# A change to a kernel

A Trainium2 kernel in raw Bass. Each change is traced through the code before it is run; then its result is given, and at the end why.

## The inputs

From the reference program:

~~~python
D_MODEL = 1024
BATCH = 1
SEQ = 512
DEPTH = 1
GRID_W = 64
CTX_LEN = 256
EPS = 1e-6
N_MOD = 6
HG_HEADS = 8
HG_DK = 128
HG_DV = 128
HG_WIDTH = HG_HEADS * HG_DK
HG_CHUNK = 32
CONV_WIDTH = D_MODEL
CONV_K = 3
N_HEADS = 16
N_KV_HEADS = 4
HEAD_DIM = 64
GQA_GROUP = N_HEADS // N_KV_HEADS
ATTN_WIDTH = N_HEADS * HEAD_DIM
KV_WIDTH = N_KV_HEADS * HEAD_DIM
Q_BLOCK = 128
ROPE_THETA = 10000.0
ATTN_SCALE = HEAD_DIM ** -0.5
N_BRANCHES = 3
IN_SPLITS = (HG_WIDTH,) * 5 + (CONV_WIDTH,) * 3 + (ATTN_WIDTH, KV_WIDTH, KV_WIDTH) + (D_MODEL,) * N_BRANCHES
IN_WIDTH = 5 * HG_WIDTH + 3 * CONV_WIDTH + ATTN_WIDTH + 2 * KV_WIDTH + N_BRANCHES * D_MODEL
N_EXPERTS = 16
EXPERT_FF = 1024
CAPACITY_FACTOR = 2
DEPTH_2 = 2
N_MIXERS = 2
N_LAYERS_A = (DEPTH_2 + 1) // 2
N_LAYERS_B = DEPTH_2 // 2
MLA_HEADS = 8
QK_NOPE = 128
QK_ROPE = 64
V_DIM = 128
Q_LORA = 384
KV_LORA = 256
SWA_HEADS = 16
SWA_KV_HEADS = 4
SWA_HEAD_DIM = 64
WINDOW = 128
D_FF = 4 * D_MODEL
BLOCK_Q = 128
def setup_inputs(seed=0):
    out = dict(first_inputs(seed))
    for name, value in second_inputs(seed + 1).items():
        if name != "x":
            out[name + "_2"] = value
    return out
def setup_inputs(seed=0):
    import zlib
    import numpy as np
    out = dict(_drawn_inputs(seed))
    spreads = {}
    factors = {'ctx': 6.885,
     'c_ctx': 2.835,
     'norm2_g': 2.966,
     'hg_norm_g': 4.711,
     'q_norm_g': 8.0,
     'k_norm_g': 8.0,
     'g_mix_2': 6.463,
     'mla_g_q_2': 8.0,
     'mla_g_kv_2': 8.0,
     'swa_b_qkv_2': 8.0,
     'swa_sinks_2': 145.909,
     'swa_b_o_2': 31.294}
    for name, (base, spread) in spreads.items():
        noise = np.random.default_rng([zlib.crc32(name.encode()), seed]).standard_normal(out[name].shape)
        drawn = base * np.exp(spread * noise) if base else spread * noise
        out[name] = jnp.asarray(drawn.astype(out[name].dtype))
    for name, factor in factors.items():
        out[name] = (out[name] * factor).astype(out[name].dtype)
    return out
~~~

## The kernel

This version passes the check below. Parts that the changes do not touch are left out, as marked.

~~~python
import numpy as np
import concourse.bass as bass
from concourse import mybir
from contextlib import ExitStack
P = 128
D = 1024
KT = D // P
T = 512
TC = 256
TA = T + TC
NT, NC_, NA = T // P, TC // P, TA // P
HG = 8
GRID_W = 64
EPS = 1e-6
NE, CAP, FF = 16, 64, 1024
NPAIR = NE // 2
LEVELS = (64, 32, 16, 8, 4, 2, 1)
NL = len(LEVELS)
SLOTS, WIDE = 4, 8
UNIT = 2048
# ... lines 21 to 23 left out
DFF = 4 * D
FT = DFF // P
# ... lines 26 to 43 left out
U_QKV = U_HG + 4 + (HG - 2) * HGU + 4
U_MERGE = U_QKV + 6
U_OUT = U_MERGE + 24
U_EXP = U_OUT + 4
# ... lines 48 to 50 left out
U_MWO = U_MUKV + 2
U_FF = (U_MWO + 4, U_MWO + 4 + 32 + 10)
U_SQKV = U_MWO + 4 + 32
U_SWO = U_SQKV + 6
N_UNITS = U_FF[1] + 32
N_STREAM = U_MD + (N_UNITS - U_MD + SLOTS - 1) // SLOTS * SLOTS
assert (U_MD - U_EXP) % WIDE == 0 and (U_MD - U_EXP) % SLOTS == 0
G_X = 0
G_ADA = G_X + 2 * KT
G_HG = G_ADA + 12
HGG = 18
G_QKV = G_HG + 10 + (HG - 2) * HGG + 10
G_MERGE = G_QKV + 14
G_OUT = G_MERGE + 48
G_H2T = G_OUT + KT
G_MD = G_H2T + 8
G_MUQ = G_MD + 6
# ... lines 68 to 77 stand in the diff
    ctx = ExitStack()
    with ctx:
        def sb(name, shape, dt=fp32):
            return ctx.enter_context(nc.sbuf_tensor(name, shape, dt))
        def sem(name):
            return ctx.enter_context(nc.semaphore(name))
        ring = [sb(f"ring{s}", [P, UNIT]) for s in range(SLOTS)]
        xT = sb("xT", [P, KT, T])
        hT = sb("hT", [P, KT, T])
        C = sb("C", [P, N_CST])
        V = sb("V", [P, N_VEC])
        cs = sb("cs", [P, KT, 32])
        mod = sb("mod", [P, 48])
        modc = sb("modc", [P, 16])
        mod2 = sb("mod2", [P, 96])
        gsc = sb("gsc", [P, 7, KT])
# ... lines 94 to 97 left out
        arena = sb("arena", [P, arena_n])
        PS = ctx.enter_context(nc.psum_tensor("PS", [P, 8, 512], fp32))
        def area(at, *shape):
            n = int(np.prod(shape))
            assert at + n <= arena_n, (at + n, arena_n)
            v = arena[:, at:at + n]
            names = "abcd"[:len(shape)]
            if len(shape) == 1:
                return v
            return v.rearrange(f"p ({' '.join(names)}) -> p {' '.join(names)}",
                               **{k: s for k, s in zip(names[1:], shape[1:])})
        def slot(u):
            j = u - U_EXP
            if 0 <= j < U_MD - U_EXP and j % WIDE >= SLOTS:
                return j % WIDE
            return u % SLOTS
        def arrival(u):
# ... lines 115 to 117 left out
            before = sum(1 for s in range(slot(u), U_EXP, SLOTS))
            if j < U_MD - U_EXP:
                return j // WIDE + 1 + (before if slot(u) < SLOTS else 0)
            return before + (U_MD - U_EXP) // WIDE + (u - U_MD) // SLOTS + 1
        ring += [area(arena_n - (WIDE - s) * UNIT, UNIT) for s in range(SLOTS, WIDE)]
        ident = C[:, C_ID:C_ID + P]
        ones = C[:, C_ONE:C_ONE + P]
        w_loaded = [sem(f"w_loaded{s}") for s in range(WIDE)]
        w_used = sem("w_used")
        mm_done = sem("mm_done")
        evac_done = sem("evac_done")
        pt_used = sem("pt_used")
        in_const, in_vec, in_x, in_cst2, in_acst, in_iota = (sem(n) for n in
            ("in_const", "in_vec", "in_x", "in_cst2", "in_acst", "in_iota"))
        vec_t, vec_ok, cs_ok, ada_sel = (sem(n) for n in ("vec_t", "vec_ok", "cs_ok", "ada_sel"))
        mods_ok = sem("mods_ok")
        n_sq, n_ss, n_r, n_h, n_mod = (sem(n) for n in ("n_sq", "n_ss", "n_r", "n_h", "n_mod"))
        x_ok = sem("x_ok")
        def unit_wait(pe, su, per=0):
            pe.wait_ge(w_loaded[slot(su)], 16 * arrival(su) + 16 * per)
        def apart(act):
            nc.scalar.activation(st8[0:1, 30:31], st8[0:1, 31:32], ACT.Copy)
            act.drain()
        def first(eng, s):
            eng.drain().then_inc(s, 1)
        pend = [0]
        def mm(out_, lhsT, rhs, start, stop_, done=None, **kw):
            ins = nc.tensor.matmul(out_, lhsT, rhs, start=start, stop=stop_, **kw)
            if done is not None:
                ins.then_inc(done, 1)
            elif pend[0]:
                ins.then_inc(w_used, pend[0])
                pend[0] = 0
        def flush(pe):
            if pend[0]:
                pe.drain().then_inc(w_used, pend[0])
                pend[0] = 0
        def bank_wait(pe, g, first_free=2):
            if isinstance(g, int) and g < 2:
                return
            pe.wait_ge(evac_done, g - 1)
        def gemm(pe, g, gp, su, per, tiles, rhs, kt=KT, ncol=T, units=None, cols=512, waits=True, ready=None):
            kpu = UNIT // cols
            for n, c0 in enumerate(tiles):
                bank = (gp + n) % 2
                bank_wait(pe, g + n)
                for k in range(kt):
                    if n == 0 and k % kpu == 0 and waits:
                        unit_wait(pe, su + k // kpu, per)
                    if n == 0 and ready is not None:
                        pe.wait_ge(n_mod, ready + k + 1)
                    w = ring[slot(su + k // kpu)][:, :].rearrange("p (k n) -> p k n", n=cols)
                    mm(PS[:, bank, 0:ncol], w[:, k % kpu, c0:c0 + P], rhs[:, k, 0:ncol],
                       k == 0, k == kt - 1, mm_done if k == kt - 1 else None)
        def gemm_tok(pe, g, gp, su, tok, toks, c0, ncol, kt=KT, cols=512):
            kpu = UNIT // cols
            bank = gp % 2
            bank_wait(pe, g)
            for m, t0 in enumerate(toks):
                for k in range(kt):
                    w = ring[slot(su + k // kpu)][:, :].rearrange("p (k n) -> p k n", n=cols)
                    last = k == kt - 1 and m == len(toks) - 1
                    mm(PS[:, bank, m * ncol:(m + 1) * ncol], tok[:, k, t0:t0 + P],
                       w[:, k % kpu, c0:c0 + ncol], k == 0, k == kt - 1, mm_done if last else None)
        def evac(act, g, gp, dst, n=T, func=ACT.Copy, w=None, **kw):
            act.wait_ge(mm_done, g + 1)
# ... lines 184 to 186 left out
            nc.scalar.activation(dst, src, func, **kw).then_inc(evac_done, 1)
        def norm_pe(pe, use, sq, kt=KT, n=T):
            for k in range(kt):
                pe.wait_ge(n_sq, NSQ[use] + k + 1)
                mm(PS[:, 7, 0:n], ones, sq[:, k, 0:n], k == 0, k == kt - 1, n_ss if k == kt - 1 else None)
        def norm_act(act, use, src, sq, kt=KT, n=T, ready=None):
            if ready is not None:
                act.wait_ge(*ready)
            for k in range(kt):
                nc.scalar.activation(sq[:, k, 0:n], src[:, k, 0:n], ACT.Square).then_inc(n_sq, 1)
            act.wait_ge(n_ss, use + 1)
            if use > 0:
                act.wait_ge(n_h, NH[use])
# ... lines 200 to 203 left out
        def norm_dve(v, use, src, dst, g=None, kt=KT, n=T):
            v.wait_ge(n_r, use + 1)
            v.drain()
            for k in range(kt):
# ... lines 208 to 210 left out
                else:
                    nc.vector.scalar_tensor_tensor(dst[:, k, 0:n], src[:, k, 0:n], g(k), rstd[:, 0:n],
                                                   ALU.mult, ALU.mult).then_inc(n_h, 1)
        def norm_shift(act, use, dst, row, sh, n=T):
            for k in range(KT):
                act.wait_ge(n_h, NH[use] + k + 1)
                nc.scalar.activation(dst[:, k, 0:n], dst[:, k, 0:n], ACT.Identity,
                                     scale=gsc[:, row, k:k + 1], bias=sh[:, k:k + 1]).then_inc(n_mod, 1)
# ... lines 219 to 221 left out
        NM = {use: KT * i for i, use in enumerate((1, 0, 2, 4, 7, 8, 9))}
        epsb = st8[:, 31:32]
        HC = area(0, KT, TC)
# ... lines 225 to 255 left out
        h_l, h_km, h_x, h_e, h_kout, h_w, h_d, h_wl = (sem(n) for n in
            ("h_l", "h_km", "h_x", "h_e", "h_kout", "h_w", "h_d", "h_wl"))
        h_T, h_kT, h_A, h_afree, h_at, h_st, h_S, h_conv = (sem(n) for n in
            ("h_T", "h_kT", "h_A", "h_afree", "h_at", "h_st", "h_S", "h_conv"))
        h_o, h_sq, h_ss, h_r, h_out = (sem(n) for n in ("h_o", "h_sq", "h_ss", "h_r", "h_out"))
        h_sl, h_sm, h_sg = (sem(n) for n in ("h_sl", "h_sm", "h_sg"))
# ... lines 262 to 264 left out
        def start_pe(pe):
# ... lines 266 to 271 left out
            for k in range(KT):
# ... lines 273 to 277 left out
                ins.then_inc(mm_done, 1)
            for k in range(KT):
# ... lines 280 to 284 left out
                ins.then_inc(mm_done, 1)
# ... lines 286 to 288 left out
            def select(i, c):
                pe.wait_ge(evac_done, G_ADA + 2 * i + c + 1)
# ... lines 291 to 294 left out
            for part in range(3):
                with pe.Fori(2 * part, 2 * part + 2) as i:
                    for c in range(2):
                        g = G_ADA + 2 * i + c
                        pe.wait_ge(evac_done, g - 1)
                        for k in range(KT):
                            q = k % 4
                            if k % 4 == 0:
                                unit_wait(pe, U_ADA + 2 * c + k // 4, i)
# ... lines 304 to 306 left out
                            if k == KT - 1:
                                ins.then_inc(mm_done, 1)
# ... lines 309 to 317 left out
        def start_act(act):
            act.wait_ge(vec_t, 3)
            nc.scalar.activation(V[:, :], PS[:, 6, 0:N_VEC], ACT.Copy).then_inc(vec_ok, 1)
# ... lines 321 to 330 left out
            for part in range(3):
                with act.Fori(2 * part, 2 * part + 2) as i:
                    for c in range(2):
                        g = G_ADA + 2 * i + c
                        act.wait_ge(mm_done, g + 1)
                        act.wait_ge(ada_sel, 2 * i + 1)
                        nc.scalar.activation(arow[:, c, :], PS[:, (G_ADA + c) % 2, :], ACT.Copy)\
                            .then_inc(evac_done, 1)
# ... lines 339 to 364 left out
        def first_products(pe, h, u, per, ready=None):
# ... lines 366 to 369 left out
        def second_products(pe, h, u, per):
            g = head_group(h)
            gemm(pe, g + 5, G_HG + 5, u + 2, per, (128, 256), hT, waits=False)
            bank = (G_HG + 7) % 2
            bank_wait(pe, g + 7)
            for d in range(2):
                for k in range(KT):
                    w = ring[slot(u + 2 + k // 4)]
                    c0 = (k % 4) * 512 + 128 + 128 * d
# ... lines 379 to 386 left out
        def ada_products(pe, h, u, per, c):
            g = head_group(h + 1) + 10 + ADA_V[c]
            bank_wait(pe, g)
            for k in range(KT):
                q, su = k % 4, u + 2 * c + k // 4
                if k % 4 == 0:
                    unit_wait(pe, su, per)
# ... lines 394 to 403 left out
        def ada_evac(act, h, par, n):
# ... lines 405 to 409 left out
            act.wait_ge(mm_done, head_group(h + 1) + 10 + n + 1)
            nc.scalar.activation(dst, PS[:, (G_HG + n) % 2, 0:w], ACT.Copy).then_inc(evac_done, 1)
# ... lines 412 to 440 left out
        def out_pe(pe, h, par, before=None, between=None):
# ... lines 442 to 476 left out
        def hgrn_pe(pe):
# ... lines 478 to 481 left out
            pe.wait_ge(n_mod, NM[0] + KT)
# ... lines 483 to 490 left out
        def evac_first(act, h, par, n):
# ... lines 492 to 495 left out
            act.wait_ge(mm_done, g + n + 1)
            nc.scalar.activation(dst, PS[:, (G_HG + n) % 2, :], ACT.Copy).then_inc(evac_done, 1)
        def evac_second(act, h, par, n):
            g = head_group(h) + 5
            act.wait_ge(mm_done, g + n + 1)
# ... lines 501 to 509 left out
            nc.scalar.activation(dst, src, ACT.Copy).then_inc(evac_done, 1)
# ... lines 511 to 591 left out
        h_gm = sem("h_gm")
# ... lines 593 to 603 left out
        def conv_dve(v, h):
            v.wait_ge(evac_done, head_group(h) + 5)
# ... lines 606 to 617 left out
            nc.vector.tensor_tensor(dst, p7, p5, ALU.mult).then_inc(h_conv, 1)
        def prep_dve(v, h, par, d):
# ... lines 620 to 624 left out
            nc.vector.tensor_tensor(hk[:, d, :], htmp, z, ALU.subtract).then_inc(h_km, 1)
# ... lines 626 to 634 left out
            nc.vector.tensor_tensor(t3, hT_[:, d, :].unsqueeze(2).broadcast_to([P, NA, P]), x3,
                                    ALU.subtract).then_inc(h_x, 1)
            v.wait_ge(h_e, n + 1)
            nc.vector.tensor_tensor(hKo[:, d, :], hKo[:, d, :], hk[:, d, :], ALU.mult)
            nc.vector.tensor_tensor(hQ[:, d, :], hQ[:, d, :], hq[:, par, :], ALU.mult).then_inc(h_kout, 1)
        def level_views(lv):
            L = LEVELS[lv]
            X = hX[:, 0:T].rearrange("p (n a l) -> p n a l", a=2, l=L)
            W = hW[:, lv, :].rearrange("p (n a l) -> p n a l", a=2, l=L)
            return L, X, W
        def levels_dve(v, h, par, d):
            def factors(lv):
                L, X, W = level_views(lv)
                mid = X[:, :, 1, 0:1].broadcast_to([P, T // (2 * L), L])
                nc.vector.tensor_tensor(W[:, :, 0, :], mid, X[:, :, 0, :], ALU.subtract)
                nc.vector.tensor_tensor(W[:, :, 1, :], X[:, :, 1, :], mid, ALU.subtract).then_inc(h_d, 1)
            def roles(lv):
                L, X, W = level_views(lv)
# ... lines 653 to 665 left out
        def scores_dve(v, h, d):
            for i in range(NT):
# ... lines 668 to 670 left out
                nc.vector.tensor_tensor(hM, PS[:, b0:b0 + 2, :].rearrange("p a b -> p (a b)"),
                                        hmask[:, d, :], ALU.mult).then_inc(h_afree, 1)
# ... lines 673 to 687 left out
        def head_dve(v, h, par, more, ada=False):
            v.wait_ge(h_sl, h + 1)
            nc.vector.scalar_tensor_tensor(hsq, hg[:, par, :], 0.0, hsq, ALU.min, ALU.subtract).then_inc(h_sm, 1)
            v.wait_ge(h_sg, h + 1)
            nc.vector.tensor_tensor(hg[:, par, :], hg[:, par, :], hsq, ALU.mult).then_inc(h_gm, 1)
# ... lines 693 to 702 left out
            if ada:
                v.wait_ge(evac_done, head_group(h + 1) + 10 + 8)
# ... lines 705 to 711 left out
            nc.vector.tensor_tensor(dst, ho, hg[:, par, :], ALU.mult).then_inc(h_out, 1)
        def hgrn_dve(v):
# ... lines 714 to 717 left out
            v.wait_ge(evac_done, G_HG + 10)
# ... lines 719 to 741 left out
        q_sq, q_ss, q_r, q_n, q_rot, q_done, kp_ok = (sem(n) for n in
            ("q_sq", "q_ss", "q_r", "q_n", "q_rot", "q_done", "kp_ok"))
        def qkv_pe(pe):
            pe.wait_ge(h_out, HG + 1)
            for j in range(14):
                g, su = G_QKV + j, U_QKV + 2 * min(j // 4, 2)
                if j < 10:
                    gemm(pe, g, g, su, 0, ((j % 4) * P,), hT)
                elif j == 10:
                    bank_wait(pe, g)
                    for t in range(2):
                        for k in range(KT):
                            w = ring[slot(su + k // 4)]
                            c0 = (k % 4) * 512 + P * t
                            mm(PS[:, g % 2, t * TC:(t + 1) * TC], w[:, c0:c0 + P], HC[:, k, :],
                               k == 0, k == KT - 1, mm_done if t == 1 and k == KT - 1 else None)
                else:
                    tok, t0 = (hT, (j - 11) * 2 * P) if j < 13 else (HC, 0)
# ... lines 760 to 797 left out
        def rotate_dve(v, x, rot, tmp, cos, sin, done):
# ... lines 799 to 801 left out
            nc.vector.tensor_tensor(x, x, tmp, ALU.add).then_inc(done, 1)
        def qkv_dve(v):
# ... lines 804 to 806 left out
            for n in range(NI):
                v.wait_ge(q_r, n + 1)
                gn = V_QN if n < 8 else V_KN
                nc.vector.scalar_tensor_tensor(items[n], items[n], V[:, gn:gn + 1], qk_r[:, n % 2, :],
                                               ALU.mult, ALU.mult).then_inc(q_n, 1)
# ... lines 812 to 824 left out
        def attention(name, E, keys, loads, score, value, store, scale, Pb, PT, bias=None, sink=None,
                      depth=2):
            a_ld, a_s, a_m, a_e, a_p, a_t, a_te, a_pv, a_oe = (sem(f"{name}_{x}") for x in
# ... lines 828 to 869 left out
            def act_(act):
# ... lines 871 to 873 left out
                with act.Fori(0, 4) as it:
                    def transposed(b):
# ... lines 876 to 880 left out
                        nc.scalar.activation(PT[:, e % 2, 0:nk, qb * P:(qb + 1) * P],
                                             TB[b % tdepth][:, 0:nk * P].rearrange("p (a b) -> p a b", b=P),
                                             ACT.Copy).then_inc(a_te, 1)
# ... lines 884 to 895 left out
                    for b in range(NB):
# ... lines 897 to 907 left out
                        done = b - lag - 1
# ... lines 909 to 913 left out
            def dve_(v):
                with v.Fori(0, 4) as it:
                    def maximum(b):
                        n = NB * it + b
                        w = keys(b % NT)[1] * P
                        S = S2[b % depth]
# ... lines 920 to 929 left out
                        else:
                            nc.vector.tensor_scalar(col(NEGMAX, b), col(MAX, b), -scale, nsink(it, b // NT),
                                                    ALU.mult, ALU.min).then_inc(a_m, 1)
                    def normalise(b):
# ... lines 934 to 940 left out
                        nc.vector.tensor_scalar(Pb[:, b % depth, 0:w], Pb[:, b % depth, 0:w], col(RECIP, b),
                                                None, ALU.mult).then_inc(a_p, 1)
# ... lines 943 to 949 left out
        def tile_of(a, i):
            return a[:, bass.ds(i, 1), :].rearrange("p a b -> p (a b)")
# ... lines 952 to 970 left out
        y_ok = sem("y_ok")
# ... lines 972 to 990 left out
        def merge_dve(v):
            v.drain().then_inc(pt_used, 2)
            with v.Fori(0, 2) as n:
                for b in range(3):
                    for t in range(4):
                        v.drain()
                        v.wait_ge(evac_done, G_MERGE + 24 * n + 8 * b + 4 + t + 1)
# ... lines 998 to 1020 left out
        def residual_dve(v, g, r, gate):
            for j in range(KT):
                v.wait_ge(evac_done, g + j + 1)
                nc.vector.scalar_tensor_tensor(xT[:, j, :], pt[:, (r + j) % 2, :], gate(j), xT[:, j, :],
                                               ALU.mult, ALU.add).then_inc(pt_used, 1)
# ... lines 1026 to 1048 left out
        in_router, r_lg, r_mx, r_ex, r_aff, r_affT, r_top, r_tt, r_blk, r_row, r_ok = (sem(n) for n in
            ("in_router", "r_lg", "r_mx", "r_ex", "r_aff", "r_affT", "r_top", "r_tt", "r_blk", "r_row", "r_ok"))
        e_g, e_xs, e_gu, e_sg, e_hid, e_T, e_hT, e_dn, e_ys, e_cb, e_acc = (sem(n) for n in
            ("e_g", "e_xs", "e_gu", "e_sg", "e_hid", "e_T", "e_hT", "e_dn", "e_ys", "e_cb", "e_acc"))
        def route_pe(pe):
            pe.wait_ge(in_router, 16)
            for m in range(NT):
                for k in range(KT):
                    if m == 0:
                        pe.wait_ge(n_mod, NM[2] + k + 1)
# ... lines 1059 to 1061 left out
            for i in range(8):
# ... lines 1063 to 1068 left out
                ins.then_inc(mm_done, 1)
# ... lines 1070 to 1091 left out
        def route_dve(v):
            v.wait_ge(r_lg, 1)
            nc.vector.tensor_reduce(mx4, PS[:, 6, 0:NT * NE].rearrange("p (m e) -> p m e", e=NE),
                                    AX.X, ALU.max, negate=True).then_inc(r_mx, 1)
# ... lines 1096 to 1104 left out
            for r in range(CAP // 8):
                cur, nxt, top = affT[0:NE, r % 2, :], affT[0:NE, 1 - r % 2, :], vals[0:NE, 8 * r:8 * r + 8]
# ... lines 1107 to 1115 left out
            nc.vector.tensor_tensor(blk[0:NE, :, :], idxf[0:NE, :].unsqueeze(1).broadcast_to([NE, NE, CAP]),
                                    C[0:NE, C_ID:C_ID + NE].unsqueeze(2).broadcast_to([NE, NE, CAP]),
                                    ALU.mult).then_inc(r_blk, 1)
# ... lines 1119 to 1133 left out
        def pair_product(pe, p, j, x_, bank, done):
            for kg in range(2):
                for e in range(2):
                    unit_wait(pe, U_EXP + 4 * j + 2 * kg + e, 3 * p)
# ... lines 1138 to 1150 left out
        def combine_pe(pe, p, half):
            pe.wait_ge(e_ys, 2 * p + half + 2)
# ... lines 1153 to 1175 left out
        def experts_pe(pe):
            pe.wait_ge(r_ok, 1)
            pe.wait_ge(evac_done, G_H2T + 8)
# ... lines 1179 to 1186 left out
        def pair_act(act, p, after):
# ... lines 1188 to 1192 left out
            nc.scalar.activation(hidT.rearrange("p a b -> p (a b)"), two, ACT.Copy).then_inc(e_hT, 1)
            for c in range(2):
# ... lines 1195 to 1197 left out
                nc.scalar.activation(ys[:, c * 512:(c + 1) * 512], PS[:, c, :], ACT.Copy,
                                     scale=wsel[:, bass.ds(p, 1)]).then_inc(e_ys, 1)
                if c == 0 and after:
                    act.wait_ge(e_g, p + 2)
                    nc.scalar.activation(xs.rearrange("p a b -> p (a b)"), two, ACT.Copy).then_inc(e_xs, 1)
        def experts_act(act):
# ... lines 1204 to 1206 left out
            nc.scalar.activation(xs.rearrange("p a b -> p (a b)"),
                                 PS[:, 4:6, :].rearrange("p a b -> p (a b)"), ACT.Copy).then_inc(e_xs, 1)
# ... lines 1209 to 1217 left out
        def pair_dve(v, p, before):
            v.drain()
            for c in range(2):
                v.wait_ge(e_gu, 4 * p + 2 * c + 2)
                v.wait_ge(e_sg, 2 * p + c + 1)
                nc.vector.tensor_tensor(hid[:, c * 512:(c + 1) * 512], sg[:, c, :], PS[:, 2 * c + 1, :],
                                        ALU.mult).then_inc(e_hid, 1)
# ... lines 1225 to 1257 left out
        in_pos, t_ang, t_cs, r2_rot, r2_done, krp_ok = (sem(n) for n in
            ("in_pos", "t_ang", "t_cs", "r2_rot", "r2_done", "krp_ok"))
        def angles_dve(v):
# ... lines 1261 to 1270 left out
            nc.vector.tensor_scalar(a, a, C[:, C_INV:C_INV + 1], None, ALU.mult)
            for i, (shift, turn) in enumerate(((np.pi / 2, 0.25), (0.0, 0.0))):
                t = cs2[:, i, :]
                v.drain()
                nc.vector.tensor_scalar(w, a, 1.0 / two_pi, turn, ALU.mult, ALU.add)
                v.drain()
                nc.vector.tensor_scalar(w, w, magic, None, ALU.add)
                v.drain()
                nc.vector.tensor_scalar(w, w, magic, None, ALU.subtract)
                v.drain()
                nc.vector.scalar_tensor_tensor(t, w, -c1, a, ALU.mult, ALU.add)
                v.drain()
                nc.vector.scalar_tensor_tensor(t, w, -c2, t, ALU.mult, ALU.add)
                v.drain()
                nc.vector.scalar_tensor_tensor(t, w, -c3, t, ALU.mult, ALU.add)
                v.drain()
                nc.vector.tensor_scalar(t, t, float(shift), 3.1415925, ALU.add, ALU.min)
# ... lines 1288 to 1293 left out
        def mla_pe(pe):
            gemm(pe, G_MD, G_MD, U_MD, 0, (0, 128, 256, 384), hT, ready=NM[4])
            pend[0] += 2
            gemm(pe, G_MD + 4, G_MD + 4, U_MD + 2, 0, (0, 128), hT)
            pend[0] += 2
            flush(pe)
# ... lines 1300 to 1302 left out
            for c in range(3):
                gemm(pe, G_MUQ + 4 * c, G_MUQ, U_MUQ + c, 0, (0, 128, 256, 384), cq, kt=QT)
                pend[0] += 1
            pe.wait_ge(n_h, NH[7])
            gemm(pe, G_MUKV, G_MUKV, U_MUKV, 0, range(0, D, P), ckv, kt=KVT, cols=1024)
            pend[0] += 1
            unit_wait(pe, U_MUKV + 1)
# ... lines 1310 to 1313 left out
            pend[0] += 1
            flush(pe)
# ... lines 1316 to 1335 left out
        def mla_dve(v):
# ... lines 1337 to 1346 left out
            for e in range(2):
                half = slice(64 * e, 64 * e + 64)
                nc.vector.tensor_copy(krp[half, e, :], kr[half, :])
            v.drain().then_inc(krp_ok, 1)
        def mla_score(pe, it, e, qb, S):
            w = (qb + 1) * P
            q = slice(qb * P, (qb + 1) * P)
            nc.tensor.matmul(S[:, 0:w], qs2[:, e, q], tile_of(kn, 2 * it + e)[:, 0:w], start=True, stop=False)
            return nc.tensor.matmul(S[:, 0:w], qs2[:, 2, q], krp[:, e, 0:w], start=False, stop=True)
        def mla_bias(it, e, qb, S):
            d = S[:, qb * P:(qb + 1) * P]
            nc.vector.tensor_tensor(d, d, C[:, C_CAUS:C_CAUS + P], ALU.add)
        def mla_value(pe, it, e):
            for t in range(NT):
                ins = nc.tensor.matmul(PS[:, 6 + e, t * P:T], vs2[:, e, t, :], PT2[:, e, t, t * P:T],
                                       start=t == 0, stop=t == NT - 1)
            return ins
        mla_att_pe, mla_att_act, mla_att_dve, mla_oe = attention(
            "mla", 2, lambda qb: (0, qb + 1),
            lambda it: [(qs2[:, 0, :], tile_of(qn, 2 * it)), (qs2[:, 1, :], tile_of(qn, 2 * it + 1)),
                        (qs2[:, 2, :], tile_of(qr, it)),
                        (vs2[:, 0, :, :], vt[:, :, bass.ds(256 * it, P)]),
# ... lines 1369 to 1423 stand in the diff
        bvs = area(15360, 256)
        snk = area(15616, 2, 16)
        kl2 = area(22016, 2, T)
        in_swa, v_ok = sem("in_swa"), sem("v_ok")
        def swa_qkv_pe(pe):
            for j in range(12):
                g, su = G_SQKV + j, U_SQKV + 2 * min(j // 4, 2)
                if j < 10:
                    gemm(pe, g, g, su, 0, ((j % 4) * P,), hT, ready=NM[8] if j == 0 else None)
                else:
                    t0 = (j - 10) * 2 * P
                    gemm_tok(pe, g, g, su, hT, (t0, t0 + P), 256, 256)
                if j in (3, 7, 11):
                    pend[0] += 2
            flush(pe)
        def swa_qkv_act(act):
            for j in range(12):
                g = G_SQKV + j
# ... lines 1442 to 1446 left out
        def swa_qkv_dve(v):
            nc.vector.memset(KP2[:, :, :, :], 0.0)
            v.drain()
            v.wait_ge(evac_done, G_SQKV + 10)
# ... lines 1451 to 1455 left out
            nc.vector.tensor_scalar(snk[:, 1, :], snk[:, 0, :], -1.0, None, ALU.mult)
            v.wait_ge(evac_done, G_SQKV + 12)
            nc.vector.tensor_tensor(VK2[:, :, :], VK2[:, :, :], bvs.unsqueeze(1).broadcast_to([P, NT, 256]),
                                    ALU.add)
# ... lines 1460 to 1464 left out
        def swa_score(pe, it, e, qb, S):
            k0, nk = swa_keys(qb)
            kp = KP2[:, bass.ds(it, 1), e % 2, :].rearrange("p a b -> p (a b)")
            return nc.tensor.matmul(S[:, 0:nk * P], qs3[:, e // 2, qb * P:(qb + 1) * P],
                                    kp[:, k0 * P:(k0 + nk) * P], start=True, stop=True)
        def swa_bias(it, e, qb, S):
            nk = swa_keys(qb)[1]
            s = S[:, 0:nk * P]
            nc.vector.scalar_tensor_tensor(s, C[:, C_DIST + (2 - nk) * P:C_DIST + 2 * P],
                                           C[:, bass.ds(C_SLOPE + 4 * it + e, 1)], s, ALU.mult, ALU.add)
# ... lines 1475 to 1482 left out
        def nsink(it, e):
            return snk[:, 1, bass.ds(4 * it + e, 1)]
        swa_att_pe, swa_att_act, swa_att_dve, swa_oe = attention(
            "swa", 4, swa_keys,
            lambda it: [(qs3[:, 0, :], tile_of(qn, 2 * it)), (qs3[:, 1, :], tile_of(qn, 2 * it + 1)),
                        (vs3, VK2[:, :, bass.ds(64 * it, 64)]), (sink4, snk[:, 0, bass.ds(4 * it, 4)])],
            swa_score, swa_value, lambda it, e: tile_of(qn, 2 * it + e // 2), 0.125, Pb2, PT2,
            bias=swa_bias, sink=lambda e: sink4[:, e:e + 1], depth=4)
        xf = area(0, KT, T)
        otok = area(4096, NT, D)
        out_done = sem("out_done")
        def end_pe(pe):
            norm_pe(pe, 10, hT)
            pe.wait_ge(n_h, NH[11])
            for i in range(8):
                g = G_FIN + i
# ... lines 1499 to 1503 left out
                ins.then_inc(mm_done, 1)
        def end_act(act):
            norm_act(act, 10, xT, hT, ready=(x_ok, 6))
            for i in range(8):
                g = G_FIN + i
                evac(act, g, g, otok[:, i // 2, (i % 2) * 512:(i % 2 + 1) * 512])
        def end_dve(v):
            norm_dve(v, 10, xT, xf, lambda k: V[:, V_GF + k:V_GF + k + 1])
        block = ctx.enter_context(nc.Block())
        @block.sync
        def _(sp):
            def load(u, used, base=0):
                if used is not None:
                    sp.wait_ge(w_used, base + used)
                src = stream[bass.ds(base + u, 1), :, :].rearrange("a p n -> (a p) n")
                sp.dma_start(ring[slot(u)][:, :], src).then_inc(w_loaded[slot(u)], 16)
            def turns(first_, last, width):
                n = (last - first_) // width
                with sp.Fori(0, n) as turn:
# ... lines 1523 to 1535 left out
            for m in range(NT):
                sp.wait_ge(evac_done, G_FIN + 2 * m + 2)
# ... lines 1538 to 1540 left out
        def _(pool):
            pool.dma_start(C[:, :], cst).then_inc(in_const, 16)
            pool.dma_start(v_rows, vecs).then_inc(in_vec, 16)
            pool.wait_ge(evac_done, G_X + 2 * KT)
# ... lines 1545 to 1587 left out
        def _(act):
# ... lines 1589 to 1598 left out
            norm_act(act, 2, xT, hT, ready=(x_ok, 1))
# ... lines 1600 to 1603 left out
            norm_act(act, 3, xT, hT, ready=(x_ok, 2))
            norm_act(act, 4, xT, hT, ready=(n_h, NH[4]))
            norm_shift(act, 4, hT, 3, mod2[:, 0:8])
# ... lines 1607 to 1609 left out
            norm_act(act, 7, xT, hT, ready=(x_ok, 3))
            norm_shift(act, 7, hT, 5, mod2[:, 24:32])
            ff_act(act, 0)
            norm_act(act, 8, xT, hT, ready=(x_ok, 4))
            norm_shift(act, 8, hT, 4, mod2[:, 48:56])
# ... lines 1615 to 1618 left out
            norm_act(act, 9, xT, hT, ready=(x_ok, 5))
            norm_shift(act, 9, hT, 6, mod2[:, 72:80])
            ff_act(act, 1)
            end_act(act)
        @block.vector
        def _(v):
            start_dve(v)
            hgrn_dve(v)
            qkv_dve(v)
            gqa_dve(v)
            merge_dve(v)
            residual_dve(v, G_OUT, 24, lambda j: mod[:, 16 + j:17 + j])
            norm_dve(v, 2, xT, hT)
            route_dve(v)
            experts_dve(v)
            norm_dve(v, 3, xT, xT, lambda k: V[:, V_FN + k:V_FN + k + 1])
            norm_dve(v, 4, xT, hT)
            angles_dve(v)
            mla_dve(v)
# ... lines 1638 to 1650 stand in the diff
    w = np.concatenate([w, np.zeros((w.shape[0], width - w.shape[1]), w.dtype)], 1) if w.shape[1] < width else w
    per = UNIT // width
    short = -kt % per
    t = w.reshape(kt, P, width)
    t = np.concatenate([t, np.zeros((short, P, width), w.dtype)]) if short else t
    return t.reshape(-1, per, P, width).transpose(0, 2, 1, 3).reshape(-1, P, UNIT)
def _chunks(w, row0=0, kt=KT, width=512):
    return [_units(w, slice(c, c + width), row0, kt, width) for c in range(0, w.shape[1], width)]
def _stream(a):
    cat = np.concatenate
    r = lambda c0, n: np.arange(c0, c0 + n)
    w_in = a["w_in"][0]
    q0 = 8 * D
    parts = _chunks(a["ada_w"][0])
    ada2 = _chunks(a["w_ada_2"][0]) + _chunks(a["w_ada_2"][1])
    for h in range(HG):
        tile = lambda s: r(s * D + h * P, P)
        parts.append(_units(w_in, cat([tile(0), tile(4), tile(5), tile(6)])))
        parts.append(_units(w_in, cat([tile(7), tile(1), tile(2), tile(3)])))
        if 0 < h < HG - 1:
            parts += ada2[4 * (h - 1):4 * h]
    parts += _chunks(w_in[:, q0:q0 + D + 512])
    g0 = q0 + D + 512
    for n in range(2):
        for b, w in enumerate((a["w_proj_a"][0], a["w_proj_b"][0], a["w_proj_c"][0])):
            parts.append(_units(w_in, r(g0 + b * D + n * 512, 512)))
            parts.append(_units(w, r(n * 512, 512)))
    parts += _chunks(a["w_out"][0])
    wg, wu, wd = a["w_gate"][0], a["w_up"][0], a["w_down"][0]
    for p in range(NPAIR):
        def pair(w, n):
            e = [_units(w[2 * p + i], r(n * 512, 512)) for i in range(2)]
            return np.stack(e, 1).reshape(-1, P, UNIT)
        for n in range(2):
            parts += [pair(wg, n), pair(wu, n)]
        for n in range(2):
            parts.append(pair(wd, n))
    dkv = a["mla_w_dkv_2"][0]
    kr = dkv[:, KVL:]
    parts += _chunks(cat([a["mla_w_dq_2"][0], dkv[:, :KVL], kr, kr, np.zeros((D, 256), kr.dtype)], 1))
    uq = a["mla_w_uq_2"][0].reshape(QL, MLA_H, NOPE + ROPE_D)
    parts += _chunks(cat([uq[:, :, :NOPE].reshape(QL, -1), uq[:, :, NOPE:].reshape(QL, -1)], 1), kt=QT)
    ukv = a["mla_w_ukv_2"][0].reshape(KVL, MLA_H, 2 * NOPE)
    parts += _chunks(cat([ukv[:, :, :NOPE].reshape(KVL, -1), ukv[:, :, NOPE:].reshape(KVL, -1)], 1),
                     kt=KVT, width=1024)
    parts += _chunks(a["mla_w_o_2"][0])
# ... lines 1697 to 1705 stand in the diff
def _vecs(a):
    f = lambda v: np.asarray(v).reshape(-1, P)
    two = lambda v: np.concatenate([v.reshape(1, 64)] * 2, 1)
    rows = [f(a["c"]), f(a["c_ctx"]), f(a["c_2"]), f(a["ada_b"]), f(a["norm1_g"]), f(a["norm2_g"]),
            f(a["final_norm_g"]), f(a["hg_norm_g"]), f(a["conv_w"]),
            f(a["b_ada_2"]), f(a["g_mix_2"]), f(a["g_mlp_2"]),
            f(a["g_final_2"]), f(a["mla_g_q_2"]), f(a["mla_g_kv_2"]), f(a["swa_b_qkv_2"]),
            f(a["swa_b_o_2"]), two(a["q_norm_g"]), two(a["k_norm_g"])]
    rows = np.concatenate(rows)
    rows = np.concatenate([rows, np.zeros((N_VEC - len(rows), P), rows.dtype)])
    return np.ascontiguousarray(rows.reshape(3, P, P).transpose(1, 0, 2))
def _constants():
    c = np.zeros((P, N_CST), np.float32)
    p = np.arange(P)
    c[:, C_ID:C_ID + P] = np.eye(P)
# ... lines 1721 to 1735 left out
    for lv, L in enumerate(LEVELS):
        same = s // (2 * L) == t // (2 * L)
        h[:, lv * P:(lv + 1) * P] = same & (s % (2 * L) < L) & (t % (2 * L) >= L)
        h[:, (NL + 1 + lv) * P:(NL + 2 + lv) * P] = same & (s % (2 * L) >= L) & (t % (2 * L) < L)
# ... lines 1740 to 1760 left out
def kernel(**inputs):
# ... lines 1762 to 1766 left out
    aps = {n: nc.dram_tensor(n, v.shape, mybir.dt.from_np(v.dtype), kind="ExternalInput").ap()
           for n, v in arrays.items()}
    out = nc.dram_tensor("out", (T, D), mybir.dt.float32, kind="ExternalOutput").ap()
    build(nc, out=out, **aps)
    r = run_bass_kernel_spmd(nc, [arrays], core_ids=[0])
    return r.results[0]["out"].reshape(1, T, D)
~~~

## The check

Each version is built for the chip and then run in the instruction-level simulator with its race detector on. The run must end, and the outputs must be finite and agree with the reference within bounds. A version can fail by a data race, a semaphore race, a deadlock, NaN or inf, wrong values, a read of memory that it has not written, or a refusal by the build. The simulator fills memory that was never written with NaN and refuses most reads of bytes that still belong to an earlier tile. The race detector takes semaphore waits and drains, with what follows from them, as order. Queue order serves between TensorE's matmuls and transposes, except in the row-tile case below; on another engine it does not order a compute instruction's write after an earlier compute instruction's read, whatever the distance. It also counts as data races, when nothing orders them, two engines on one PSUM bank and 32-partition quadrant, reads included; two matmuls from different row tiles of one tiling mode into one bank and quadrant; and two Pool instructions in which different Q7 cores both read or both write the same 16 partitions, the cores being counted from each operand's start partition. A wait on an engine's compute instruction covers its earlier compute instructions. Most reads of SBUF or PSUM bytes last written under another tensor's name are refused, padding included.

## Change 1, to the kernel above

~~~diff
--- before.py
+++ after.py
@@ -68,10 +68,10 @@
 G_MUKV = G_MUQ + 12
 G_MWO = G_MUKV + 16
 G_FF0 = G_MWO + KT
-G_SQKV = G_FF0 + FT
+G_SQKV = G_FF0
 G_SWO = G_SQKV + 12
 G_FF1 = G_SWO + KT
-G_FIN = G_FF1 + FT
+G_FIN = G_FF1
 def build(nc, stream, vecs, cst, hcst, acst, iota, x, ctxt, router, pos, sinks, bv, out):
     fp32, i32, u32 = mybir.dt.float32, mybir.dt.int32, mybir.dt.uint32
     ALU, ACT, AX = mybir.AluOpType, mybir.ActivationFunctionType, mybir.AxisListType
@@ -1369,55 +1369,187 @@
                         (vs2[:, 1, :, :], vt[:, :, bass.ds(256 * it + P, P)])],
             mla_score, mla_value, lambda it, e: tile_of(qn, 2 * it + e), float((NOPE + ROPE_D) ** -0.5),
             Pb2, PT2, bias=mla_bias, depth=4)
-        fh = area(0, FT, T)
-        f_h, f_mm, f_x = (sem(n) for n in ("f_h", "f_mm", "f_x"))
+        HN = T // 2
+        KH = KT // 2
+        QF = 16
+        T_fh = area(0, 2, 4, KH, HN)
+        Sw = area(8192, 2, 4, KH, HN)
+        Xc = area(16384, 2, 2, 2, HN)
+        Uq = area(18432, 3, 2, HN)
+        T_h = area(20480, 4, KH, HN)
+        fh = area(24576, 2, KT, T)
+        q_p, q_x, q_d, q_ca, q_cd, q_s, q_t = (sem(n) for n in ("q_p", "q_x", "q_d", "q_ca", "q_cd", "q_s", "q_t"))
+        f_sq = sem("f_sq")
+        FF_ORDER = [(1, 0, 0), (1, 0, 1), (1, 1, 0), (1, 1, 1), (2, 0, 0), (2, 0, 1), (1, 2, 0), (1, 2, 1),
+                    (2, 1, 0), (2, 1, 1), (1, 3, 0), (1, 3, 1), (2, 2, 0), (2, 2, 1), (2, 3, 0), (2, 3, 1)]
+        N_F1 = sum(1 for f in FF_ORDER if f[0] == 1)
+        def bank_of(q, b):
+            return PS[:, 4 * (q % 2) + b, :].rearrange("p (a b) -> p a b", a=2)
+        def corner_done(q):
+            L, n = q // QF, q % QF
+            kind = FF_ORDER[n][0]
+            before = sum(1 for f in FF_ORDER[:n + 1] if f[0] == kind)
+            return (q_ca, N_F1 * L + before) if kind == 1 else (q_cd, (QF - N_F1) * L + before)
+        def halves(x):
+            return {(r, c): x[:, KH * r:KH * r + KH, HN * c:HN * c + HN] for r in range(2) for c in range(2)}
+        def weight_blocks(u):
+            w = [ring[slot(u + r)][:, :].rearrange("p (k n) -> p k n", n=512) for r in range(2)]
+            return {(c, r): w[r][:, :, 256 * c:256 * c + 256] for r in range(2) for c in range(2)}
+        def quad_pe(pe, q, u, X, Tt, top=None, rest=None):
+            A, B = weight_blocks(u), halves(X)
+            S = Sw[:, q % 2, :, :, :]
+            def product(n, bank, w, x, fresh):
+                for i in range(2):
+                    for k in range(KH):
+                        last = i == 1 and k == KH - 1
+                        mm(PS[:, 4 * (q % 2) + bank, i * HN:(i + 1) * HN], w[:, k, i * P:(i + 1) * P], x[:, k, :],
+                           fresh and i == 0 and k == 0, last, q_p if last else None, skip_group_check=True)
+            unit_wait(pe, u)
+            if q >= 2:
+                pe.wait_ge(*corner_done(q - 2))
+            if top is not None:
+                pe.wait_ge(*top)
+            product(1, 0, A[0, 0], B[0, 0], True)
+            pe.wait_ge(q_s, 4 * q + 1)
+            if rest is not None:
+                pe.wait_ge(q_t, rest + 1)
+            if q >= 2:
+                pe.wait_ge(q_d, 4 * (q - 2) + 4)
+            product(2, 1, S[:, 0, :, :], Tt[:, 0, :, :], True)
+            pe.wait_ge(q_s, 4 * q + 2)
+            if rest is not None:
+                pe.wait_ge(q_t, rest + 2)
+            product(3, 2, S[:, 2, :, :], Tt[:, 2, :, :], True)
+            pe.wait_ge(q_s, 4 * q + 3)
+            if rest is not None:
+                pe.wait_ge(q_t, rest + 3)
+            product(4, 3, S[:, 1, :, :], Tt[:, 1, :, :], True)
+            unit_wait(pe, u + 1)
+            pe.wait_ge(q_x, 2 * q + 1)
+            product(5, 0, A[0, 1], B[1, 0], False)
+            pe.wait_ge(q_s, 4 * q + 4)
+            pe.wait_ge(q_x, 2 * q + 2)
+            product(6, 1, S[:, 3, :, :], B[1, 1], False)
+            if rest is not None:
+                pe.wait_ge(q_t, rest + 4)
+            pe.wait_ge(q_d, 4 * q + 1)
+            product(7, 2, A[1, 1], Tt[:, 3, :, :], False)
+            pend[0] += 2
+        def quad_act(act, q):
+            if q >= 2:
+                act.wait_ge(q_d, 4 * (q - 2) + 2)
+            act.wait_ge(q_p, 7 * q + 1)
+            nc.scalar.activation(Xc[:, q % 2, 0, :, :], bank_of(q, 0), ACT.Copy).then_inc(q_x, 1)
+            act.wait_ge(q_p, 7 * q + 2)
+            nc.scalar.activation(Xc[:, q % 2, 1, :, :], bank_of(q, 1), ACT.Copy).then_inc(q_x, 1)
+        def weight_sums(v, q, u):
+            A = weight_blocks(u)
+            S = Sw[:, q % 2, :, :, :]
+            unit_wait(v, u)
+            unit_wait(v, u + 1)
+            nc.vector.tensor_tensor(S[:, 0, :, :], A[1, 0], A[1, 1], ALU.add).then_inc(q_s, 1)
+            nc.vector.tensor_tensor(S[:, 2, :, :], A[0, 0], A[1, 0], ALU.subtract).then_inc(q_s, 1)
+            v.drain()
+            nc.vector.tensor_tensor(S[:, 1, :, :], S[:, 0, :, :], A[0, 0], ALU.subtract).then_inc(q_s, 1)
+            v.drain()
+            nc.vector.tensor_tensor(S[:, 3, :, :], A[0, 1], S[:, 1, :, :], ALU.subtract).then_inc(q_s, 1)
+        def moving_sums(v, X, Tt, ready=None):
+            B = halves(X)
+            if ready is not None:
+                v.wait_ge(n_mod, ready + KH)
+            nc.vector.tensor_tensor(Tt[:, 0, :, :], B[0, 1], B[0, 0], ALU.subtract).then_inc(q_t, 1)
+            if ready is not None:
+                v.wait_ge(n_mod, ready + KT)
+            nc.vector.tensor_tensor(Tt[:, 2, :, :], B[1, 1], B[0, 1], ALU.subtract).then_inc(q_t, 1)
+            v.drain()
+            nc.vector.tensor_tensor(Tt[:, 1, :, :], B[1, 1], Tt[:, 0, :, :], ALU.subtract).then_inc(q_t, 1)
+            v.drain()
+            nc.vector.tensor_tensor(Tt[:, 3, :, :], B[1, 0], Tt[:, 1, :, :], ALU.subtract).then_inc(q_t, 1)
+        def quad_mid(v, q):
+            v.wait_ge(q_x, 2 * q + 2)
+            v.wait_ge(q_p, 7 * q + 3)
+            nc.vector.tensor_tensor(Uq[:, 0, :, :], Xc[:, q % 2, 1, :, :], bank_of(q, 2), ALU.add).then_inc(q_d, 1)
+            v.wait_ge(q_p, 7 * q + 4)
+            nc.vector.tensor_tensor(Uq[:, 1, :, :], Xc[:, q % 2, 0, :, :], bank_of(q, 3), ALU.add).then_inc(q_d, 1)
         def ff_pe(pe, L, use):
-            g0 = (G_FF0, G_FF1)[L]
-            with pe.Fori(0, 4) as i:
-                for c in range(2):
-                    gemm(pe, g0 + 8 * i + 4 * c, g0, U_FF[L] + 2 * c, i, (0, 128, 256, 384), hT,
-                         ready=NM[use] if c == 0 else None)
-                    pend[0] += 2
-                flush(pe)
-            pe.wait_ge(f_h, FT * (L + 1))
-            with pe.Fori(0, 2) as n:
-                pe.wait_ge(f_x, 8 * L + 4 * n + 1)
-                for kc in range(4):
-                    for j in range(4):
-                        for k in range(KT):
-                            su = U_FF[L] + 16 + 2 * kc + k // 4
-                            if j == 0 and k % 4 == 0:
-                                unit_wait(pe, su, 2 * n)
-                            c0 = (k % 4) * 512 + j * P
-                            last = kc == 3 and k == KT - 1
-                            mm(PS[:, 4 + j, :], ring[slot(su)][:, c0:c0 + P], fh[:, 8 * kc + k, :],
-                               kc == 0 and k == 0, last, f_mm if last else None, skip_group_check=True)
-                    pend[0] += 2
-                flush(pe)
+            for n, (kind, kc, part) in enumerate(FF_ORDER):
+                q, u, t0 = QF * L + n, U_FF[L] + 2 * n, 20 * L
+                if kind == 1:
+                    first_use = n == 0
+                    quad_pe(pe, q, u, hT, T_h, (n_mod, NM[use] + KH) if first_use else None,
+                            t0 if first_use else None)
+                else:
+                    fresh = part == 0
+                    quad_pe(pe, q, u, fh[:, kc % 2, :, :], T_fh[:, kc % 2, :, :, :],
+                            (f_sq, 4 * L + kc + 1) if fresh else None, t0 + 4 + 4 * kc if fresh else None)
+            flush(pe)
         def ff_act(act, L):
-            g0 = (G_FF0, G_FF1)[L]
-            with act.Fori(0, 4) as i:
-                for j in range(8):
-                    act.wait_ge(mm_done, g0 + 8 * i + j + 1)
-                    apart(act)
-                    nc.scalar.activation(tile_of(fh, 8 * i + j), PS[:, (g0 + j) % 2, :], ACT.Relu)\
-                        .then_inc(evac_done, 1)
-        def ff_dve(v, L):
-            if L == 0:
-                first(v, f_x)
-            g0 = (G_FF0, G_FF1)[L]
-            with v.Fori(0, 4) as i:
-                for j in range(8):
-                    t = tile_of(fh, 8 * i + j)
-                    v.wait_ge(evac_done, g0 + 8 * i + j + 1)
-                    nc.vector.tensor_tensor(t, t, t, ALU.mult).then_inc(f_h, 1)
-            with v.Fori(0, 2) as n:
-                for j in range(4):
-                    v.wait_ge(f_mm, 8 * L + 4 * n + j + 1)
-                    gate = mod2[:, bass.ds(48 * L + 40 + j + 4 * n, 1)]
-                    t = tile_of(xT, 4 * n + j)
-                    nc.vector.scalar_tensor_tensor(t, PS[:, 4 + j, :], gate, t, ALU.mult, ALU.add)\
-                        .then_inc(f_x, 1)
+            for n, (kind, kc, part) in enumerate(FF_ORDER):
+                q = QF * L + n
+                quad_act(act, q)
+                if kind == 1:
+                    act.wait_ge(q_p, 7 * q + 5)
+                    nc.scalar.activation(fh[:, kc % 2, 4 * part:4 * part + 2, 0:HN], bank_of(q, 0), ACT.Relu)\
+                        .then_inc(q_ca, 1)
+        def relu_squares(v, L, n, q, kc, part):
+            f = fh[:, kc % 2, 4 * part:4 * part + 4, :]
+            c11, c12 = f[:, 0:2, 0:HN], f[:, 0:2, HN:T]
+            c21, c22 = f[:, 2:4, 0:HN], f[:, 2:4, HN:T]
+            def square(c):
+                return nc.vector.scalar_tensor_tensor(c, c, 0.0, c, ALU.max, ALU.mult)
+            nc.vector.tensor_tensor(c22, Uq[:, 1, :, :], Uq[:, 0, :, :], ALU.add)
+            v.wait_ge(q_p, 7 * q + 6)
+            nc.vector.tensor_tensor(c12, Uq[:, 1, :, :], bank_of(q, 1), ALU.add).then_inc(q_d, 1)
+            v.wait_ge(*corner_done(q))
+            nc.vector.tensor_tensor(c11, c11, c11, ALU.mult)
+            v.drain()
+            square(c22)
+            square(c12)
+            v.wait_ge(q_p, 7 * q + 7)
+            nc.vector.tensor_tensor(c21, Uq[:, 1, :, :], bank_of(q, 2), ALU.add).then_inc(q_d, 1)
+            v.drain()
+            square(c21)
+            v.drain()
+            if part == 1:
+                v.drain().then_inc(f_sq, 1)
+        def add_to_x(v, L, q, part):
+            def gated(c, r, half, done=None):
+                for i in range(2):
+                    j = 4 * part + 2 * r + i
+                    x_ = xT[:, j, HN * half:HN * half + HN]
+                    ins = nc.vector.scalar_tensor_tensor(x_, c[:, i, :], mod2[:, 48 * L + 40 + j:48 * L + 41 + j], x_,
+                                                         ALU.mult, ALU.add)
+                if done is not None:
+                    ins.then_inc(done, 1)
+            nc.vector.tensor_tensor(Uq[:, 0, :, :], Uq[:, 1, :, :], Uq[:, 0, :, :], ALU.add)
+            v.wait_ge(q_p, 7 * q + 5)
+            gated(bank_of(q, 0), 0, 0, q_cd)
+            gated(Uq[:, 0, :, :], 1, 1)
+            v.wait_ge(q_p, 7 * q + 6)
+            nc.vector.tensor_tensor(Uq[:, 2, :, :], Uq[:, 1, :, :], bank_of(q, 1), ALU.add).then_inc(q_d, 1)
+            v.drain()
+            gated(Uq[:, 2, :, :], 0, 1)
+            v.wait_ge(q_p, 7 * q + 7)
+            nc.vector.tensor_tensor(Uq[:, 1, :, :], Uq[:, 1, :, :], bank_of(q, 2), ALU.add).then_inc(q_d, 1)
+            v.drain()
+            gated(Uq[:, 1, :, :], 1, 0)
+            v.drain()
+        def ff_dve(v, L, use):
+            for n, (kind, kc, part) in enumerate(FF_ORDER):
+                q, u = QF * L + n, U_FF[L] + 2 * n
+                if n == 0:
+                    moving_sums(v, hT, T_h, NM[use])
+                    weight_sums(v, q, u)
+                quad_mid(v, q)
+                if n + 1 < QF:
+                    weight_sums(v, q + 1, u + 2)
+                v.drain()
+                if kind == 1:
+                    relu_squares(v, L, n, q, kc, part)
+                    if part == 1:
+                        moving_sums(v, fh[:, kc % 2, :, :], T_fh[:, kc % 2, :, :, :])
+                else:
+                    add_to_x(v, L, q, part)
             v.drain().then_inc(x_ok, 1)
         KP2 = area(10240, 4, 2, T)
         VK2 = area(14336, NT, 256)
@@ -1638,13 +1770,13 @@
             mla_att_dve(v)
             residual_dve(v, G_MWO, 32, lambda j: mod2[:, 16 + j:17 + j])
             norm_dve(v, 7, xT, hT)
-            ff_dve(v, 0)
+            ff_dve(v, 0, 7)
             norm_dve(v, 8, xT, hT)
             swa_qkv_dve(v)
             swa_att_dve(v)
             residual_dve(v, G_SWO, 40, lambda j: mod2[:, 64 + j:65 + j])
             norm_dve(v, 9, xT, hT)
-            ff_dve(v, 1)
+            ff_dve(v, 1, 9)
             end_dve(v)
 def _units(w, cols, row0=0, kt=KT, width=512):
     w = w[row0:row0 + kt * P][:, cols]
@@ -1697,9 +1829,9 @@
     for layer in range(2):
         if layer:
             parts += _chunks(a["swa_w_qkv_2"][0]) + _chunks(a["swa_w_o_2"][0])
-        parts += _chunks(a["w_ff1_2"][layer])
-        for n in range(2):
-            parts += [_units(a["w_ff2_2"][layer], r(n * 512, 512), row0=k * D) for k in range(4)]
+        f1 = _chunks(a["w_ff1_2"][layer])
+        f2 = [[_units(a["w_ff2_2"][layer], r(n * 512, 512), row0=k * D) for n in range(2)] for k in range(4)]
+        parts += f1[0:4] + f2[0] + f1[4:6] + f2[1] + f1[6:8] + f2[2] + f2[3]
     s = cat(parts)
     assert s.shape[0] == N_UNITS, s.shape
     return cat([s, np.zeros((N_STREAM - N_UNITS, P, UNIT), s.dtype)])
~~~

### Trace

1. Hunks in order.
 - `G_SQKV = G_FF0`, `G_FIN = G_FF1`: the feed-forward (FF) no longer counts in `mm_done`/`evac_done`.
 - New arena views: T_fh, Sw, Xc, Uq, T_h, fh. Semaphores q_p, q_x, q_d, q_ca, q_cd, q_s, q_t, f_sq replace f_h, f_mm, f_x.
 - `quad_pe`, `quad_act`, `weight_sums`, `moving_sums`, `quad_mid`: a seven-product block multiply on banks 4*(q%2)+0..3.
 - `ff_pe`, `ff_act`, `relu_squares`, `add_to_x`, `ff_dve`: unrolled, 16 quads per layer.
 - Calls gain `use`. `_stream` reorders the FF units.

2. Space. T_fh 0..8192, Sw 8192..16384, Xc 16384..18432, Uq 18432..19968, T_h 20480..24576, fh 24576..32768 words. The views do not overlap. `arena_n` is in left-out lines, so the total cannot be formed. With ring 8192 and xT+hT 8192 words out of 208 KiB (53248 words), 32768 is possible.

3. Algebra. S0=A21+A22, S2=A11-A21, S1=S0-A11, S3=A12-S1; T0=B12-B11, T2=B22-B12, T1=B22-T0, T3=B21-T1. Bank 0 is A11B11, then +A12B21 = C11. Bank 1 is S0T0, then +S3B22. Bank 2 is S2T2, then +A22T3. Bank 3 is S1T1. Uq0 = bank 1 (early) + bank 2 (early), Uq1 = A11B11 + S1T1. C22 = Uq1+Uq0, C12 = Uq1+bank 1, C21 = Uq1+bank 2. These are the seven-product identities, with the sign of T3 absorbed.

4. Accumulation flags. `fresh and i == 0 and k == 0` starts once per bank. The Trainium skill's PSUM page says first_mm clears the bits of the whole 2 KiB bank, so the i=1 columns find clear bits and overwrite. Products 5 to 7 start nothing and add. Values are right.

5. Weight order. `f1[0:4] + f2[0] + f1[4:6] + f2[1] + f1[6:8] + f2[2] + f2[3]` gives 8+4+4+4+4+4+4 = 32 units, matching FF_ORDER: n=0..3 kind 1, 4,5 kind 2 with kc 0, 6,7 kind 1 with kc 2, and so on. Column half c of a unit gives tiles 2c+i, which agrees with `f[:, 0:2]` and `f[:, 2:4]`, and with j = 4*part+2*r+i in the gate.

6. Counts. q_s: four per quad in the order S0, S2, S1, S3. PE waits 4q+1 for S0, +2 for S2, +3 for S1, +4 for S3. q_t: order T0, T2, T1, T3, five calls per layer, so 20L. Kind 2 has base t0+4+4*kc; kc 0..3 are produced at n=1, 3, 7, 11. corner_done: n=0 gives q_ca>=1, n=4 gives q_cd>=1, n=15 in layer 1 gives q_cd>=16. All agree with the increments.

7. PSUM. Can PE overwrite a bank that is being read? Product 1 of q waits corner_done(q-2), the last read of bank 0; product 2 waits q_d 4(q-2)+4, which covers the reads of banks 1, 2 and 3. Within q, product 5 waits q_x 2q+1, product 6 q_x 2q+2, product 7 q_d 4q+1. DVE reads bank 1 only after q_p 7q+6 and bank 2 again after 7q+7. ACT and DVE share bank 0 in a kind 2 quad, but DVE has passed q_x 2q+2 by then. q=0 and 1 have no such wait; their first matmul waits n_mod, which follows ACT's evacuations and norm read of bank 7, and through n_h DVE's reads. No collision.

8. Buffers between engines. Sw[(q+1)%2] is rewritten after quad_mid(q), which waited q_p 7q+4, so the reads of quad q-1 are complete. Xc[q%2] is rewritten after q_d 4(q-2)+2, both of its reads. fh[0] is rewritten at n=6 by ACT after q_p 7q+5 and by DVE after q_p 7q+4; its PE readers are n=4,5. T_fh[0] is rewritten at n=7. fh[1] is rewritten at n=10 after readers 8,9. DVE's earlier reads in `moving_sums` precede its later q_s increments, on which PE and hence ACT rest.

9. Ring. DVE now reads units too. PE waits q_s 4q+4 before product 6, and w_used rises on the next quad's first matmul or in `flush`. So no reload overtakes DVE's reads. The counts of two per two units are kept.

10. Deadlock? DVE in trip n does quad_mid(q), then weight_sums(q+1), needing units u+2,u+3; these need w_used from quad q-1, carried by quad q's first matmul, already complete by q_p 7q+4. PE product 2 of q+1 needs q_s already issued. PE n=4 waits f_sq>=1, set at n=1; n=14 waits f_sq>=4, set at n=11. ACT of kind 1 waits q_p 7q+5, which needs only q_x 2q+1 from ACT. Last trip: weight_sums is skipped by `n + 1 < QF`. No cycle.

11. hT readiness. Product 1 waits NM+KH; the lower rows are read in product 5, after q_t rest+2, which DVE issues after NM+KT. Closed.

12. DVE against itself, kind 1. c22 and c12 are written, `v.drain()` follows, then they are squared; c21 is added, drained, squared, drained. max(c,0)*c is relu squared. c11 comes from ACT under q_ca. Writes to Uq in the next quad come after the final drain.

13. DVE against itself, kind 2. Uq2 and the last Uq1 are each drained before `gated`. Uq0 is not: `tensor_tensor(Uq[:, 0...])`, then `wait_ge(q_p, 7q+5)`, two bank 0 instructions, then `gated(Uq[:, 0, :, :], 1, 1)`. Is this a race? It is a read after a write, with two DVE instructions between. The Trainium skill's VectorE page measures stale reads only for consecutive instructions and says one intervening DVE op removes them. The check denies distance only to a write after a read. Probably accepted, though this is the thinnest point. The in-place Uq1 write after the Uq1 reads has the drain after Uq2's add.

14. Neighbours. SWA's first gemm meets bank_wait at once, but its matmul waits NM[8], after x_ok 4, which DVE raises after a drain. The group removals of 32 keep bank parity. The DMA into bvs/snk (15360..) overlaps Sw as it overlapped the old fh; its wait is in left-out lines. Norm 8 overwrites hT after x_ok 4, with all PE reads covered by q_p 7q+7.

15. Forecast: counts, banks and algebra close. The riskiest new access is the read of Uq0 in `add_to_x`, carried by the two instructions of `gated(bank_of(q, 0), 0, 0, q_cd)`. A pass is expected, with a data race as the remaining risk.

Verdict before the run: it passes the check (chance of passing: 73 in 100).

### Result

The version failed with a data race.

~~~text
RaceCondition: Single-core race (core 0)
READ(arena) without proper synchronization with prior op WRITE(arena) which is DVE instruction #1696, but this READ is only synchronized with DVE instructions through #1695.
Prior Instruction I-11132 : DVE TensorTensor out=[dt.float32@arena_set+18432:[[33100, 128], [1, 512]]] in=[dt.float32@arena_set+18944:[[33100, 128], [1, 512]], dt.float32@arena_set+18432:[[33100, 128], [1, 512]]] op=AluOpType.add 
Current Instruction I-11136 : DVE TensorScalarPtr out=[dt.float32@xT_set+1280:[[4096, 128], [1, 256]]] in=[dt.float32@arena_set+18432:[[33100, 128], [1, 256]], dt.float32@mod2_set+42:[[96, 128], [1, 1]], dt.float32@xT_set+1280:[[4096, 128], [1, 256]]] op0=AluOpType.mult reverse0=False op1=AluOpType.add reverse1=False apply_transpose=False is_tensor_scalar_addr=False is_scalar_tensor_tensor=True is_tensor_tensor_scan=False negate_second_output=False 
~~~

## Trying a fix

Step 13 singled out this access. Write I-11132 is the in-place `Uq[:, 0]` add at arena+18432; I-11136 is the first instruction of `gated(Uq[:, 0, :, :], 1, 1)`. Synchronization reaches #1695, not write #1696: the intervening instructions are no order. A drain must follow the add.

~~~diff
--- before.py
+++ after.py
@@ -1523,4 +1523,5 @@
                     ins.then_inc(done, 1)
             nc.vector.tensor_tensor(Uq[:, 0, :, :], Uq[:, 1, :, :], Uq[:, 0, :, :], ALU.add)
+            v.drain()
             v.wait_ge(q_p, 7 * q + 5)
             gated(bank_of(q, 0), 0, 0, q_cd)
~~~

The drain completes the `Uq[:, 0]` add before either half is read. The `Uq[:, 2]` and final `Uq[:, 1]` values already have drains, as do the squares and the sums. No count or space changes, and no cyclic wait is added. The remaining risk is a fault that the first race hid, chiefly a left-out wait near `bvs` or `snk` that may depend on the reduced group numbers. Chance of passing: 80 in 100.

The patched version passed the check.

The pass confirms that the missing drain was the fault and that the race hid no other fault that this check finds; the patched version was not run on a chip. The added `v.drain()` is real completion order, so it cures the race. No other place needs mending. The left-out wait for `bvs` or `snk`, a risk guessed at in the forecast, caused no failure.

## Why change 1 failed

The check's text decides: waits and drains give order, and queue order serves only between TensorE's matmuls and transposes, except in the row-tile case. The old `ff_dve` kept no DVE-written scratch here: it took each product from PSUM after `f_mm`.

The Trainium skill's VectorE page, measured on trn2, says one intervening DVE op removes stale reads. Two stand here, so by that measurement only the checker objects. The page adds that AWS's compiler wants a semaphore for such a read.

The trace in hindsight. Step 13 reached the exact pair and closed it wrongly: "The check denies distance only to a write after a read. Probably accepted". It took a sentence about writes after reads as permission for a read after a write. It also used a silicon measurement to settle what the checker takes as order.

The printed code offered a contrast. The Uq2 add and the last Uq1 add are each followed by `v.drain()` before `gated`, and the Uq0 add alone was not. Step 15 ranked this access correctly as the riskiest but still forecast a pass.

Step 2 could not form the arena total; the message's partition step of 33100 words covers the 32768 used by the new views.

To carry over. When a change adds a DVE write to scratch that a later DVE instruction reads, find the drain, or the wait that follows from that write, between the two; under this checker intervening DVE instructions and a wait on unrelated PE work gave no order.
